# A change to a kernel

A Trainium2 kernel in Tile for eight cores. Each change is traced through the code before it is run; then its result is given, and at the end why.

## The inputs

From the reference program:

~~~python
D_MODEL = 1024
BATCH = 1
SEQ = 1024
DEPTH = 1
CTX_LEN = 256
GRID_W = 64
D_CONV = 1024
CONV_W = 3
N_HEADS = 8
DK = 64
DV = 128
D_MLSTM = N_HEADS * DV
D_FF = 4 * D_MODEL
CHUNK = 128
N_DIR = 2
N_BRANCH = 2
EPS = 1e-6
STATE_SPLITS = (N_HEADS * DK, D_MLSTM, N_DIR * N_HEADS, N_DIR * N_HEADS)
REST_SPLITS = (N_HEADS * DK, D_MLSTM, D_CONV, D_CONV, D_CONV, N_BRANCH * D_MODEL)
COL_SPLITS = STATE_SPLITS + REST_SPLITS
D_IN = sum(COL_SPLITS)
N_STATE_COLS = sum(STATE_SPLITS)
COL_OFFSETS = tuple(np.cumsum(COL_SPLITS)[:-1].tolist())
STATE_OFFSETS = tuple(np.cumsum(STATE_SPLITS)[:-1].tolist())
F_GATE_OFFSET = N_HEADS * DK + D_MLSTM + N_DIR * N_HEADS
kernel_name = "hybrid_conv_mlstm_prefix_dit"
_drawn_inputs = setup_float32
def setup_float32(seed: int = 0) -> dict:
    key = jax.random.key(0)
    ks = jax.random.split(key, 20)
    def nrm(k, shape, s):
        return jax.random.normal(k, shape, jnp.float32) * s
    b_in = nrm(ks[7], (DEPTH, D_IN), 0.02)
    b_in = b_in.at[:, F_GATE_OFFSET:F_GATE_OFFSET + N_DIR * N_HEADS].add(
        jnp.tile(jnp.linspace(3.0, 6.0, N_HEADS), N_DIR))
    return {
        "x": nrm(ks[0], (BATCH, SEQ, D_MODEL), 1.0),
        "c": nrm(ks[1], (BATCH, D_MODEL), 1.0),
        "ctx": nrm(ks[2], (BATCH, CTX_LEN, D_MODEL), 1.0),
        "c_ctx": nrm(ks[3], (D_MODEL,), 1.0),
        "w_mod": nrm(ks[4], (DEPTH, D_MODEL, 6 * D_MODEL), 0.5 * D_MODEL ** -0.5),
        "b_mod": nrm(ks[5], (DEPTH, 6 * D_MODEL), 0.02),
        "norm1_w": 1.0 + nrm(ks[6], (DEPTH, D_MODEL), 0.02),
        "w_in": nrm(ks[8], (DEPTH, D_MODEL, D_IN), D_MODEL ** -0.5),
        "b_in": b_in,
        "conv_w": nrm(ks[9], (DEPTH, CONV_W, D_CONV), 0.5),
        "mlstm_norm_w": 1.0 + nrm(ks[10], (DEPTH, D_MLSTM), 0.02),
        "w_conv_out": nrm(ks[11], (DEPTH, D_CONV, D_MODEL), D_CONV ** -0.5),
        "w_mlstm_out": nrm(ks[12], (DEPTH, D_MLSTM, D_MODEL), D_MLSTM ** -0.5),
        "w_out": nrm(ks[13], (DEPTH, D_MODEL, D_MODEL), D_MODEL ** -0.5),
        "norm2_w": 1.0 + nrm(ks[14], (DEPTH, D_MODEL), 0.02),
        "w_ff1": nrm(ks[15], (DEPTH, D_MODEL, D_FF), D_MODEL ** -0.5),
        "w_ff2": nrm(ks[16], (DEPTH, D_FF, D_MODEL), D_FF ** -0.5),
        "final_norm_w": 1.0 + nrm(ks[17], (D_MODEL,), 0.02),
    }
def setup_float32(seed=0):
    import zlib
    import numpy as np
    out = dict(_drawn_inputs(seed))
    spreads = {}
    factors = {'ctx': 24.792,
     'c_ctx': 27.344,
     'norm1_w': 6.798,
     'mlstm_norm_w': 64.0,
     'norm2_w': 48.784,
     'final_norm_w': 8.045,
     'w_mlstm_out': 3.082}
    for name, (base, spread) in spreads.items():
        noise = np.random.default_rng([zlib.crc32(name.encode()), seed]).standard_normal(out[name].shape)
        drawn = base * np.exp(spread * noise) if base else spread * noise
        out[name] = __import__('jax').numpy.asarray(drawn.astype(out[name].dtype))
    for name, factor in factors.items():
        out[name] = (out[name] * factor).astype(out[name].dtype)
    return out
def setup_inputs():
    return {k: jnp.asarray(v).astype(jnp.bfloat16) for k, v in setup_float32(0).items()}
~~~

## The kernel

This version passes the check below. Parts that the changes do not touch are left out, as marked.

~~~python
# ... lines 1 to 5 stand in the diff
ACT = mybir.ActivationFunctionType
ALU = mybir.AluOpType
P = 128
T = 1024
D = 1024
KD = 8
# ... lines 12 to 17 stand in the diff
        "conv_w": (None, None, EIGHT),
# ... lines 19 to 22 left out
def kernel(tc, ins, outs):
# ... lines 24 to 28 left out
    pid = nc.partition_id()
# ... lines 30 to 35 stand in the diff
        wp = pool("wp", 5)
        rot = pool("rot", 2)
        sm = pool("sm", 2)
        dram = es.enter_context(tc.tile_pool(name="dram", bufs=1, space=bass.MemoryType.DRAM))
        ps_mm = es.enter_context(tc.psum_pool(name="ps_mm", bufs=4))
        ps_tr = es.enter_context(tc.psum_pool(name="ps_tr", bufs=2))
        ps_sm = es.enter_context(tc.psum_pool(name="ps_sm", bufs=2))
        def mmt(shape, dt=F32, name="mm"):
            return ps_mm.tile(shape, dt, name=name, tag="mm")
        def trt(shape, dt=BF16, name="tr"):
            return ps_tr.tile(shape, dt, name=name, tag="tr")
        def smt(shape, dt=F32, name="sm"):
            return ps_sm.tile(shape, dt, name=name, tag="sm")
# ... lines 49 to 55 left out
        xst = big.tile([P, 10, D], BF16, name="xst", tag="xst")
        def load_x(i):
            src, r = (ctx, i) if i < 2 else (x, i - 2)
# ... lines 59 to 61 left out
        wmrg = big.tile([P, KD, 2, P], BF16, name="wmrg", tag="wmrg")
        wcv = big.tile([P, KD, 3, P], BF16, name="wcv", tag="wcv")
# ... lines 64 to 76 left out
        for s in range(3):
            nc.sync.dma_start(out=wcv[:, :, s, :], in_=w6[:, :, 1 + s, bass.ds(pid * P, P)])
        for s in range(2):
            nc.sync.dma_start(out=wmrg[:, :, s, :], in_=w6[:, :, 4 + s, bass.ds(pid * P, P)])
        def kview(w, half):
            return w.rearrange("(k p) n -> p k n", p=P)[:, :, half * 512:(half + 1) * 512]
        srcs = [kview(ins["w_conv_out"][0], hf) for hf in range(2)]
        srcs += [kview(ins["w_mlstm_out"][0], hf) for hf in range(2)]
# ... lines 85 to 99 stand in the diff
        xo = big.tile([P, D], BF16, name="xo")
# ... lines 101 to 107 stand in the diff
                                pattern=[[-1, P]], channel_multiplier=1)
        identb = cst.tile([P, P], BF16, name="identb")
        nc.gpsimd.tensor_copy(out=identb[:], in_=identf[:])
        onesb = cst.tile([1, P], BF16, name="onesb")
        nc.gpsimd.memset(onesb[:], 1.0)
        bm_row = cst.tile([1, 2, P], BF16, name="bm_row")
        bm_v = b_mod.rearrange("o (s d) -> o s d", d=D)
# ... lines 115 to 124 left out
        bmg = cst.tile([1, 2, P], BF16, name="bmg")
# ... lines 126 to 132 left out
        def rsqrt(dst, ss, n, scale):
            t = sm.tile([P, n], F32, name="rs_t", tag="rs_t")
            nc.gpsimd.tensor_scalar(out=t[:], in0=ss, scalar1=scale, scalar2=EPS, op0=ALU.mult, op1=ALU.add)
            nc.gpsimd.tensor_tensor(out=dst, in0=t[:], in1=halfneg[:, 0:n], op=ALU.pow)
        ps_v = trt([P, 16], BF16, name="ps_v")
        nc.tensor.transpose(ps_v[:], cv[:], identb[0:16, 0:16])
        ct = cst.tile([P, 16], F32, name="ct")
# ... lines 140 to 144 left out
        st = cst.tile([P, 2, KD], BF16, name="st")
# ... lines 146 to 156 left out
        xT = big.tile([P, KD, 1280], BF16, name="xT", tag="xT")
        ss = cst.tile([P, 10], F32, name="ss")
        rstd = cst.tile([P, 10], F32, name="rstd")
        def tok_T(i):
            tp = trt([P, KD, P], BF16, name="tp")
            for k in range(KD):
                nc.tensor.transpose(tp[:, k], xst[:, i, k * P:(k + 1) * P], identb[:])
            if i % 3 == 2:
                nc.scalar.copy(out=xT[:, :, i * P:(i + 1) * P], in_=tp[:])
            else:
# ... lines 167 to 175 stand in the diff
        nc.vector.tensor_copy(out=vt[:], in_=ps_w[:])
        nc.vector.tensor_copy(out=wr0[:, :, 256:260],
                              in_=wg[:].rearrange("p k (g h) -> p k g h", h=8)[:, :, :, bass.ds(pid, 1)].rearrange("p k g h -> p k (g h)"))
        nc.vector.tensor_copy(out=br[:, 256:260],
                              in_=bg[:].rearrange("p (g h) -> p g h", h=8)[:, :, bass.ds(pid, 1)].rearrange("p g h -> p (g h)"))
        nc.vector.tensor_scalar(out=wr0[:, :, 64:128], in0=wr0[:, :, 64:128], scalar1=0.125, scalar2=None, op0=ALU.mult)
        nc.vector.tensor_scalar(out=br[:, 64:128], in0=br[:, 64:128], scalar1=0.125, scalar2=None, op0=ALU.mult)
# ... lines 183 to 187 left out
        scl = cst.tile([P, 2, KD], F32, name="scl")
# ... lines 189 to 191 left out
        shb = cst.tile([P, 2, KD, 2], BF16, name="shb")
# ... lines 193 to 196 left out
        for a, dst, go, lo in ((1, wc, 192, 64), (0, wx, 256, 0)):
# ... lines 198 to 204 left out
        for a, lo, hi in ((1, 64, 260), (0, 0, 388)):
            pc = mmt([P, 388], name="pcb")
# ... lines 207 to 221 left out
        def proj_in(i):
# ... lines 223 to 242 left out
        def qk_T(g):
            nc.gpsimd.tensor_copy(out=zsb[:, 2 + 4 * g:6 + 4 * g, 0, 128:192], in_=zsb[:, 2 + 4 * g:6 + 4 * g, 0, 0:64])
            tq = trt([P, 2, 4, P], BF16, name="tq")
            for n in range(4):
                nc.tensor.transpose(tq[:, 0, n], zsb[:, 2 + 4 * g + n, 0, 0:128], identb[:])
            for n in range(4):
                nc.tensor.transpose(tq[:, 1, n], zsb[:, 2 + 4 * g + n, 0, 64:192], identb[:])
# ... lines 250 to 269 stand in the diff
        antif = cst.tile([P, P], F32, name="antif")
# ... lines 271 to 275 left out
        hsel = cst.tile([1, 2, P], F32, name="hsel")
# ... lines 277 to 290 stand in the diff
        nc.gpsimd.memset(MR[:], 0.0)
        MP = cst.tile([1, 2, 2, 12], F32, name="MP")
# ... lines 293 to 302 stand in the diff
                nc.tensor.matmul(pcc[:, s:s + 1], lhsT=wcv[:, k, s, :], rhs=shb[:, 0, k, 0:1], start=(k == 0), stop=(k == 7))
# ... lines 304 to 311 stand in the diff
        for lo, hi, cbt, off in ((0, 2, cbc, 192), (2, 10, cbx, 256)):
            nc.vector.tensor_add(out=G[:].rearrange("p g d i -> p (g d) i")[:, :, lo:hi], in0=gs[:].rearrange("p i g -> p g i")[:, :, lo:hi],
                                 in1=cbt[:, off:off + 4].unsqueeze(2).to_broadcast([P, 4, hi - lo]))
# ... lines 315 to 319 left out
        nc.scalar.activation(ef[:], af[:], ACT.Exp, scale=-1.0)
        lf1 = cst.tile([P, 64], F32, name="lf1")
# ... lines 322 to 387 stand in the diff
        nc.tensor.matmul(ps_g[:, 1], lhsT=ig, rhs=antif[:], start=True, stop=True)
        nc.tensor.matmul(ps_g[:, 2], lhsT=lf[:], rhs=identf[:], start=True, stop=True)
# ... lines 390 to 395 left out
        cm = cst.tile([64, P], F32, name="cm")
# ... lines 397 to 408 stand in the diff
        nc.vector.tensor_copy(out=crow[:, :, 1, 0:2], in_=pcr[:, :, 1, 0:2][:, :, ::-1])
        nc.vector.tensor_copy(out=crow[:, :, 1, 2:10], in_=pcr[:, :, 1, 2:10][:, :, ::-1])
        for d in range(2):
            nc.vector.tensor_tensor_scan(out=MP[:, 0, d, 1:11], data0=crow[:, 0, d], data1=crow[:, 1, d],
                                         initial=0.0, op0=ALU.max, op1=ALU.add)
        nc.vector.tensor_sub(out=MP[:, 1, :, 0:10], in0=MP[:, 0, :, 1:11], in1=crow[:, 1])
        nc.vector.tensor_copy(out=MR[:, :, 0, 0:10], in_=MP[:, :, 0, 0:10])
        nc.vector.tensor_copy(out=MR[:, :, 1, 0:2], in_=MP[:, :, 1, 0:2][:, :, ::-1])
# ... lines 417 to 423 stand in the diff
        for d in range(2):
            nc.tensor.matmul(ps_b[:, 128:138], lhsT=hsel[:, d], rhs=dif[:, d], start=(d == 0), stop=(d == 1))
        nc.vector.tensor_scalar(out=abm[:, 2], in0=cm[:], scalar1=ps_b[0:64, 138:139], scalar2=None, op0=ALU.max)
        abt = cst.tile([64, 3, P], F32, name="abt")
        nc.vector.tensor_copy(out=abt[0:32], in_=abm[0:32])
        nc.vector.tensor_copy(out=abt[32:64], in_=abm[32:64, :, ::-1])
# ... lines 430 to 440 stand in the diff
        Ev = E[:, 0:60].rearrange("p (q d j) -> p q d j", q=3, d=2)
        nc.vector.tensor_sub(out=Ev[:, 0], in0=cols[:, 0, :, 0:10], in1=mbv[:, 1, :, 0:10])
        nc.vector.tensor_sub(out=Ev[:, 1], in0=mbv[:, 0, :, 0:10], in1=cols[:, 2, :, 0:10])
        nc.vector.scalar_tensor_tensor(out=Ev[:, 2], in0=cols[:, 1, :, 0:10], scalar=-1.0, in1=cols[:, 2, :, 0:10], op0=ALU.mult, op1=ALU.subtract)
        nc.vector.tensor_scalar(out=Ev[:, 2], in0=Ev[:, 2], scalar1=88.0, scalar2=None, op0=ALU.min)
        nc.vector.tensor_copy(out=E[:, 60:70], in_=mb[:, 128:138])
# ... lines 447 to 466 stand in the diff
            for q in range(n):
                nc.tensor.matmul(ps_u[:, q], lhsT=kw[:, i0 + q].rearrange("p d k -> p (d k)"), rhs=zsb[:, i0 + q, 1, 0:129], start=True, stop=True)
# ... lines 469 to 482 stand in the diff
        nc.gpsimd.tensor_scalar(out=wnh[:], in0=vt[:, 19:20], scalar1=0.5, scalar2=None, op0=ALU.mult)
        tqs = trt([P, 8, P], BF16, name="tqs")
        for cc in range(8):
            nc.tensor.transpose(tqs[:, cc], qs[:, cc].rearrange("p d k -> p (d k)"), identb[:])
        qsT = big.tile([P, 8, P], BF16, name="qsT")
        nc.vector.tensor_copy(out=qsT[:], in_=tqs[:])
        Dt = big.tile([P, 8, 2, P], BF16, name="Dt", tag="wmod1")
        def dmat(cp):
            ps_d = mmt([P, 2, 2, P], name="ps_d")
            for n in range(2):
                cc = cp * 2 + n
                for d in range(2):
# ... lines 495 to 501 stand in the diff
            for n in range(4):
                nc.tensor.matmul(ps_s[:, n], lhsT=kqT[:, 4 * g + n, :], rhs=qT[:, 4 * g + n, :], start=True, stop=True)
            return ps_s
        hA = big.tile([P, 8, P], F32, name="hA", tag="rB")
# ... lines 506 to 508 left out
        def hout(cc):
            i = cc + 2
            ps_n = mmt([P, 2, 129], name="ps_n")
            nc.tensor.matmul(ps_n[:].rearrange("p d v -> p (d v)"), lhsT=qsT[:, cc], rhs=Cb[:, cc].rearrange("p d v -> p (d v)"),
                             start=True, stop=False)
            for d in range(2):
                nc.tensor.matmul(ps_n[:, d], lhsT=Dt[:, cc, d], rhs=zsb[:, i, 1, 0:129], start=False, stop=(d == 1))
            dn = sm.tile([P, 2], F32, name="dn", tag="dn")
# ... lines 517 to 522 stand in the diff
            hj = sm.tile([P, P], BF16, name="hj", tag="hj")
            nc.scalar.activation(hj[:], hA[:, cc], ACT.Square, accum_out=hss[:, cc:cc + 1])
        def hfin(g):
            sl = slice(4 * g, 4 * g + 4)
            rsqrt(hr[:, sl], hss[:, sl], 4, 1.0 / P)
            ty = trt([P, 4, P], BF16, name="ty")
            for n in range(4):
                cc = 4 * g + n
                nc.vector.scalar_tensor_tensor(out=y[:, cc], in0=hA[:, cc], scalar=hr[:, cc:cc + 1], in1=to1[:, cc, :], op0=ALU.mult, op1=ALU.mult)
# ... lines 532 to 573 stand in the diff
                for k in range(KD):
# ... lines 575 to 613 stand in the diff
        nc.vector.tensor_copy(out=mod2[:], in_=ps_2[:])
# ... lines 615 to 630 stand in the diff
            for f in range(4):
                for k in range(KD):
                    nc.tensor.matmul(pf[:, f], lhsT=wts[6 + nb][:, k, f * P:(f + 1) * P], rhs=h2T[:, k, :], start=(k == 0), stop=(k == 7))
            stream()
            rl = rot.tile([P, 512], F32, name="rl", tag="junk", bufs=1)
            pff = pf[:].rearrange("p f t -> p (f t)")
# ... lines 637 to 657 stand in the diff
~~~

## The check

Each version is built for the chip and then run in the instruction-level simulator with its race detector on. The run must end, and the outputs must be finite and agree with the reference within bounds. A version can fail by a data race, a semaphore race, a deadlock, NaN or inf, wrong values, a read of memory that it has not written, or a refusal by the build. The simulator fills memory that was never written with NaN and refuses most reads of bytes that still belong to an earlier tile. Tile gives a tile its slot at its first write; tiles of one tag take their slots in the order in which the code first writes them, while other ready work may be reordered; a deadlock over slots is found when the kernel is built. The race detector takes semaphore waits and drains, with what follows from them, as order. Queue order serves between TensorE's matmuls and transposes, except in the row-tile case below; on another engine it does not order a compute instruction's write after an earlier compute instruction's read, whatever the distance. It also counts as data races, when nothing orders them, two engines on one PSUM bank and 32-partition quadrant, reads included; two matmuls from different row tiles of one tiling mode into one bank and quadrant; and two Pool instructions in which different Q7 cores both read or both write the same 16 partitions, the cores being counted from each operand's start partition. A wait on an engine's compute instruction covers its earlier compute instructions. Most reads of SBUF or PSUM bytes last written under another tensor's name are refused, padding included.

## Change 1, to the kernel above

~~~diff
--- before.py
+++ after.py
@@ -1,5 +1,6 @@
 from contextlib import ExitStack
 from concourse import bass, mybir
+from concourse.libnrt import PhysicalAddress, get_dma_mask_from_physical, logical_to_physical_core_id
 from concourse.kernels.custom_comms.mesh import tile_mesh_allgather_device, tile_mesh_alltoall_device
 F32 = mybir.dt.float32
 BF16 = mybir.dt.bfloat16
@@ -12,6 +13,7 @@
 EPS = 1e-6
 BIG = -1.0e30
 GROUPS = [list(range(8))]
+NSLOT = 9
 EIGHT = ("core_a", "core_b", "hbm")
 def input_shard_spec():
     return {
@@ -30,6 +32,8 @@
     with ExitStack() as es:
         es.enter_context(nc.allow_non_contiguous_dma("sliced weights"))
         es.enter_context(nc.allow_low_precision("bf16 operands"))
+        ET = mybir.EngineType
+        es.enter_context(tc.manual_schedule(engines={ET.PE, ET.DVE, ET.Activation, ET.Pool, ET.SP}))
         pool = lambda name, bufs=1: es.enter_context(tc.sbuf_pool(name=name, bufs=bufs))
         cst = pool("cst")
         big = pool("big")
@@ -85,15 +89,15 @@
         srcs += [kview(ins["w_out"][0], hf) for hf in range(2)]
         srcs += [ins["w_ff1"][0].rearrange("(k p) n -> p k n", p=P)[:, :, nb * 512:(nb + 1) * 512] for nb in range(8)]
         srcs += [ins["w_ff2"][0][kq * 1024:(kq + 1) * 1024, hf * 512:(hf + 1) * 512].rearrange("(k p) n -> p k n", p=P)
-                 for kq in range(4) for hf in range(2)]
+                 for hf in range(2) for kq in range(4)]
         wts = []
-        def stream(n=1, at=None):
+        slots = [wp.tile([P, KD, 512], BF16, name=f"ws{i}", tag=f"ws{i}", bufs=1)[:] for i in range(5)]
+        def stream(n=1):
             for _ in range(n):
                 if len(wts) < len(srcs):
-                    t = wp.tile([P, KD, 512], BF16, name="wt", tag="wt") if at is None else at.pop(0)
-                    nc.sync.dma_start(out=t[:] if at is None else t, in_=srcs[len(wts)])
-                    wts.append(t if at is None else t)
-        stream(3)
+                    t = slots[len(wts) % NSLOT]
+                    nc.sync.dma_start(out=t, in_=srcs[len(wts)])
+                    wts.append(t)
         wmod2 = big.tile([P, KD, 4, P], BF16, name="wmod2", tag="wmod2")
         for s in range(4):
             nc.sync.dma_start(out=wmod2[:, :, s, :], in_=wm_v[:, :, 2 + s, bass.ds(pid * P, P)])
@@ -101,7 +105,7 @@
         nc.sync.dma_start(out=xo[:], in_=x[bass.ds(pid * P, P), :])
         fw = cst.tile([P, D], BF16, name="fw")
         nc.sync.dma_start(out=fw[:], in_=ins["final_norm_w"][:].rearrange("(o d) -> o d", o=1).to_broadcast([P, D]))
-        stream(2)
+        stream(5)
         identf = cst.tile([P, P], F32, name="identf")
         nc.gpsimd.memset(identf[:], 0.0)
         nc.gpsimd.affine_select(out=identf[:], in_=identf[:], compare_op=ALU.not_equal, fill=1.0, base=0,
@@ -167,9 +171,9 @@
                 nc.vector.tensor_copy(out=xT[:, :, i * P:(i + 1) * P], in_=tp[:])
             junk = rot.tile([P, D], BF16, name="junk", tag="junk", bufs=1)
             nc.scalar.activation(junk[:], xst[:, i, :], ACT.Square, accum_out=ss[:, i:i + 1])
-        for i in range(4):
+        for i in range(2):
             tok_T(i)
-        rsqrt(rstd[:, 0:4], ss[:, 0:4], 4, 1.0 / D)
+        rsqrt(rstd[:, 0:2], ss[:, 0:2], 2, 1.0 / D)
         ps_w = trt([P, 23], BF16, name="ps_w")
         nc.tensor.transpose(ps_w[:], vec[:], identb[0:23, 0:23])
         vt = cst.tile([P, 23], F32, name="vt")
@@ -250,20 +254,17 @@
             nc.vector.tensor_copy(out=qT[0:64, 4 * g:4 * g + 4, :], in_=tq[0:64, 0])
             nc.scalar.copy(out=kqT[:, 4 * g:4 * g + 4, :], in_=tq[:, 1])
         proj_in(0)
+        tok_T(2)
+        proj_in(1)
+        tok_T(3)
+        rsqrt(rstd[:, 2:4], ss[:, 2:4], 2, 1.0 / D)
+        proj_in(2)
         tok_T(4)
-        proj_in(1)
+        proj_in(3)
         tok_T(5)
-        proj_in(2)
+        rsqrt(rstd[:, 4:6], ss[:, 4:6], 2, 1.0 / D)
+        proj_in(4)
         tok_T(6)
-        proj_in(3)
-        tok_T(7)
-        rsqrt(rstd[:, 4:8], ss[:, 4:8], 4, 1.0 / D)
-        proj_in(4)
-        tok_T(8)
-        proj_in(5)
-        tok_T(9)
-        rsqrt(rstd[:, 8:10], ss[:, 8:10], 2, 1.0 / D)
-        proj_in(6)
         nc.gpsimd.dma_start(out=bmg[:], in_=bi_v[:, 4:6, bass.ds(pid * P, P)])
         bm2_row = cst.tile([1, 4, P], BF16, name="bm2_row")
         nc.gpsimd.dma_start(out=bm2_row[:], in_=bm_v[:, 2:6, bass.ds(pid * P, P)])
@@ -277,14 +278,16 @@
         nc.gpsimd.memset(hsel[:], 0.0)
         nc.gpsimd.memset(hsel[:, 0, 0:64], 1.0)
         nc.gpsimd.memset(hsel[:, 1, 64:128], 1.0)
-        negib = cst.tile([64, 64], BF16, name="negib")
-        nc.gpsimd.tensor_scalar(out=negib[:], in0=identf[0:64, 0:64], scalar1=-1.0, scalar2=None, op0=ALU.mult)
+        negib = cst.tile([P, 64], BF16, name="negib")
+        nc.gpsimd.tensor_scalar(out=negib[:], in0=identf[:, 0:64], scalar1=-1.0, scalar2=None, op0=ALU.mult)
         mask = cst.tile([P, 2, P], BF16, name="mask")
         nc.gpsimd.memset(mask[:], 0.0)
         nc.gpsimd.affine_select(out=mask[:, 0], in_=mask[:, 0], compare_op=ALU.is_ge, fill=BIG, base=0,
                                 pattern=[[1, P]], channel_multiplier=-1)
         nc.gpsimd.affine_select(out=mask[:, 1], in_=mask[:, 1], compare_op=ALU.is_ge, fill=BIG, base=0,
                                 pattern=[[-1, P]], channel_multiplier=1)
+        Mb = cst.tile([P, 3, P], BF16, name="Mb")
+        nc.gpsimd.memset(Mb[:], 0.0)
         G = cst.tile([P, 2, 2, 32], F32, name="G")
         nc.gpsimd.memset(G[:], 0.0)
         MR = cst.tile([1, 2, 2, 32], F32, name="MR")
@@ -293,10 +296,19 @@
         nc.gpsimd.memset(MP[:], 0.0)
         Cb = big.tile([P, 8, 2, 129], BF16, name="Cb")
         nc.gpsimd.memset(Cb[:], 0.0)
+        proj_in(5)
+        tok_T(7)
+        rsqrt(rstd[:, 6:8], ss[:, 6:8], 2, 1.0 / D)
+        qk_T(0)
+        proj_in(6)
+        tok_T(8)
         proj_in(7)
-        qk_T(0)
+        tok_T(9)
+        rsqrt(rstd[:, 8:10], ss[:, 8:10], 2, 1.0 / D)
+        wl1 = big.tile([P, 2, KD, 640], BF16, name="wl1", tag="xst")
+        slots += [wl1[:, 0, :, 0:512], wl1[:, 1, :, 0:512]]
+        stream(2)
         proj_in(8)
-        proj_in(9)
         pcc = smt([P, 3], name="pcc")
         for s in range(3):
             for k in range(KD):
@@ -304,8 +316,59 @@
         cc3 = cst.tile([P, 3], F32, name="cc3")
         nc.vector.tensor_add(out=cc3[:], in0=pcc[:], in1=vt[:, 20:23])
         for k in range(KD):
-            eng = nc.gpsimd if k % 2 else nc.vector
-            eng.tensor_scalar(out=wcv[:, k], in0=wcv[:, k], scalar1=scl[:, 0, k:k + 1], scalar2=None, op0=ALU.mult)
+            nc.vector.tensor_scalar(out=wcv[:, k], in0=wcv[:, k], scalar1=scl[:, 0, k:k + 1], scalar2=None, op0=ALU.mult)
+        snd_ag = big.tile([P, 8, 3, P], BF16, name="snd_ag")
+        rcv_ag = big.tile([P, 8, 3, P], BF16, name="rcv_ag")
+        rB = big.tile([P, 2, 512], F32, name="rB", tag="rB")
+        conv_ps = {}
+        def rstd_rows(hh):
+            pr = mmt([P, 4, P], name="pr")
+            for n in range(4):
+                for v in range(2):
+                    nc.tensor.matmul(pr[:, n], lhsT=rh[:, v, hh * 4 + n:hh * 4 + n + 1].to_broadcast([P, P]), rhs=identb[:],
+                                     start=(v == 0), stop=(v == 1))
+            nc.scalar.copy(out=rB[:, hh], in_=pr[:].rearrange("p n t -> p (n t)"))
+        def conv_mm(hh, s):
+            pc = mmt([P, 512], name="pc")
+            for k in range(KD):
+                nc.tensor.matmul(pc[:], lhsT=wcv[:, k, s, :], rhs=xT[:, k, 256 + hh * 512:256 + hh * 512 + 512], start=(k == 0), stop=(k == 7))
+            t = rot.tile([P, 512], BF16, name="ct", tag=f"ct{s}")
+            nc.vector.tensor_mul(out=t[:], in0=pc[:], in1=rB[:, hh])
+            conv_ps[hh, s] = t
+        def conv_fin(hh):
+            gcs = rot.tile([P, 512], BF16, name="gcs", tag="gcs", bufs=1)
+            nc.scalar.activation(gcs[:], conv_ps[hh, 1][:], ACT.Identity, bias=cc3[:, 1:2])
+            u = rot.tile([P, 8, 64], BF16, name="u", tag="u", bufs=1)
+            nc.vector.scalar_tensor_tensor(out=u[:].rearrange("p r w -> p (r w)"), in0=conv_ps[hh, 0][:], scalar=cc3[:, 0:1], in1=gcs[:],
+                                           op0=ALU.add, op1=ALU.mult)
+            a2 = rot.tile([P, 8, 64], F32, name="a2", tag="junk", bufs=1)
+            nc.scalar.activation(a2[:], u[:], ACT.Copy, scale=vt[:, 17:18])
+            nc.vector.scalar_tensor_tensor(out=a2[:, :, 1:64], in0=u[:, :, 0:63], scalar=vt[:, 16:17], in1=a2[:, :, 1:64], op0=ALU.mult, op1=ALU.add)
+            nc.vector.scalar_tensor_tensor(out=a2[:, :, 0:63], in0=u[:, :, 1:64], scalar=vt[:, 18:19], in1=a2[:, :, 0:63], op0=ALU.mult, op1=ALU.add)
+            gbs = rot.tile([P, 512], BF16, name="gbs", tag="gbs", bufs=1)
+            nc.scalar.activation(gbs[:], conv_ps[hh, 2][:], ACT.Identity, bias=cc3[:, 2:3])
+            nc.gpsimd.tensor_mul(out=snd_ag[:, hh * 4:(hh + 1) * 4, 0, :], in0=gbs[:].rearrange("p (s t) -> p s t", t=P),
+                                 in1=a2[:].rearrange("p (s r) w -> p s (r w)", s=4))
+        def merge_const():
+            pm = mmt([P, 256], name="pm")
+            for k in range(KD):
+                nc.tensor.matmul(pm[:], lhsT=shb[:, 0, k, 0:1].to_broadcast([P, P]), rhs=wmrg[:, k].rearrange("p s d -> p (s d)"), start=(k == 0), stop=False)
+            nc.tensor.matmul(pm[:], lhsT=onesb[:], rhs=bmg[:].rearrange("o s d -> o (s d)"), start=False, stop=True)
+            t = cst.tile([P, 256], F32, name="cbm")
+            nc.scalar.copy(out=t[:], in_=pm[:])
+            for k in range(KD):
+                nc.vector.tensor_scalar(out=wmrg[:, k], in0=wmrg[:, k], scalar1=scl[:, 0, k:k + 1], scalar2=None, op0=ALU.mult)
+            return t
+        def merge_mm(cc):
+            pg = mmt([P, 256], name="pg")
+            for k in range(KD):
+                nc.tensor.matmul(pg[:], lhsT=xT[:, k, (cc + 2) * P:(cc + 3) * P], rhs=wmrg[:, k].rearrange("p s d -> p (s d)"),
+                                 start=(k == 0), stop=(k == 7))
+            t = sm.tile([P, 256], F32, name="mg", tag="mg")
+            nc.vector.scalar_tensor_tensor(out=t[:], in0=pg[:], scalar=rstd[:, cc + 2:cc + 3], in1=cbm[:], op0=ALU.mult, op1=ALU.add)
+            nc.scalar.activation(snd_ag[:, cc, 1:3].rearrange("p s d -> p (s d)"), t[:], ACT.Tanh, scale=0.5)
+        cbm = merge_const()
+        proj_in(9)
         gs = cst.tile([P, 10, 4], F32, name="gs")
         nc.vector.tensor_add(out=gs[:], in0=graw[:, :, 0:4], in1=graw[:, :, 4:8])
         nc.vector.tensor_mul(out=gs[:], in0=gs[:], in1=rstd[:].unsqueeze(2).to_broadcast([P, 10, 4]))
@@ -322,66 +385,13 @@
         nc.scalar.activation(lf1[:], ef[:], ACT.Ln, bias=1.0)
         lf = cst.tile([P, 64], F32, name="lf")
         nc.vector.scalar_tensor_tensor(out=lf[:], in0=fg, scalar=0.0, in1=lf1[:], op0=ALU.min, op1=ALU.subtract)
-        snd_a = big.tile([P, 8, P], BF16, name="snd_a")
-        rcv_a = big.tile([P, 8, P], BF16, name="rcv_a")
-        snd_g = big.tile([P, 8, 2, P], BF16, name="snd_g")
-        rcv_g = big.tile([P, 8, 2, P], BF16, name="rcv_g")
+        qk_T(1)
         rh = cst.tile([P, 2, 8], BF16, name="rh")
         nc.vector.tensor_copy(out=rh[:, 0], in_=rstd[:, 2:10])
         nc.vector.tensor_sub(out=rh[:, 1], in0=rstd[:, 2:10], in1=rh[:, 0])
-        rB = big.tile([P, 2, 512], F32, name="rB", tag="rB")
-        conv_ps = {}
-        def rstd_rows(hh):
-            pr = mmt([P, 4, P], name="pr")
-            for n in range(4):
-                for v in range(2):
-                    nc.tensor.matmul(pr[:, n], lhsT=rh[:, v, hh * 4 + n:hh * 4 + n + 1].to_broadcast([P, P]), rhs=identb[:],
-                                     start=(v == 0), stop=(v == 1))
-            nc.scalar.copy(out=rB[:, hh], in_=pr[:].rearrange("p n t -> p (n t)"))
-        def conv_mm(hh, s):
-            pc = mmt([P, 512], name="pc")
-            for k in range(KD):
-                nc.tensor.matmul(pc[:], lhsT=wcv[:, k, s, :], rhs=xT[:, k, 256 + hh * 512:256 + hh * 512 + 512], start=(k == 0), stop=(k == 7))
-            t = rot.tile([P, 512], BF16, name="ct", tag=f"ct{s}")
-            nc.vector.tensor_mul(out=t[:], in0=pc[:], in1=rB[:, hh])
-            conv_ps[hh, s] = t
-        def conv_fin(hh):
-            gcs = rot.tile([P, 512], BF16, name="gcs", tag="gcs", bufs=1)
-            nc.scalar.activation(gcs[:], conv_ps[hh, 1][:], ACT.Identity, bias=cc3[:, 1:2])
-            u = rot.tile([P, 8, 64], BF16, name="u", tag="u", bufs=1)
-            nc.vector.scalar_tensor_tensor(out=u[:].rearrange("p r w -> p (r w)"), in0=conv_ps[hh, 0][:], scalar=cc3[:, 0:1], in1=gcs[:],
-                                           op0=ALU.add, op1=ALU.mult)
-            a2 = rot.tile([P, 8, 64], F32, name="a2", tag="junk", bufs=1)
-            nc.scalar.activation(a2[:], u[:], ACT.Copy, scale=vt[:, 17:18])
-            nc.vector.scalar_tensor_tensor(out=a2[:, :, 1:64], in0=u[:, :, 0:63], scalar=vt[:, 16:17], in1=a2[:, :, 1:64], op0=ALU.mult, op1=ALU.add)
-            nc.vector.scalar_tensor_tensor(out=a2[:, :, 0:63], in0=u[:, :, 1:64], scalar=vt[:, 18:19], in1=a2[:, :, 0:63], op0=ALU.mult, op1=ALU.add)
-            gbs = rot.tile([P, 512], BF16, name="gbs", tag="gbs", bufs=1)
-            nc.scalar.activation(gbs[:], conv_ps[hh, 2][:], ACT.Identity, bias=cc3[:, 2:3])
-            nc.gpsimd.tensor_mul(out=snd_a[:, hh * 4:(hh + 1) * 4, :].rearrange("p s t -> p (s t)"), in0=gbs[:],
-                                 in1=a2[:].rearrange("p r w -> p (r w)"))
-        def merge_const():
-            pm = mmt([P, 256], name="pm")
-            for k in range(KD):
-                nc.tensor.matmul(pm[:], lhsT=shb[:, 0, k, 0:1].to_broadcast([P, P]), rhs=wmrg[:, k].rearrange("p s d -> p (s d)"), start=(k == 0), stop=False)
-            nc.tensor.matmul(pm[:], lhsT=onesb[:], rhs=bmg[:].rearrange("o s d -> o (s d)"), start=False, stop=True)
-            t = cst.tile([P, 256], F32, name="cbm")
-            nc.scalar.copy(out=t[:], in_=pm[:])
-            for k in range(KD):
-                nc.gpsimd.tensor_scalar(out=wmrg[:, k], in0=wmrg[:, k], scalar1=scl[:, 0, k:k + 1], scalar2=None, op0=ALU.mult)
-            return t
-        def merge_mm(cc):
-            pg = mmt([P, 256], name="pg")
-            for k in range(KD):
-                nc.tensor.matmul(pg[:], lhsT=xT[:, k, (cc + 2) * P:(cc + 3) * P], rhs=wmrg[:, k].rearrange("p s d -> p (s d)"),
-                                 start=(k == 0), stop=(k == 7))
-            t = sm.tile([P, 256], F32, name="mg", tag="mg")
-            nc.vector.scalar_tensor_tensor(out=t[:], in0=pg[:], scalar=rstd[:, cc + 2:cc + 3], in1=cbm[:], op0=ALU.mult, op1=ALU.add)
-            nc.scalar.activation(snd_g[:, cc].rearrange("p s d -> p (s d)"), t[:], ACT.Tanh, scale=0.5)
         rstd_rows(0)
-        cbm = merge_const()
-        qk_T(1)
+        rstd_rows(1)
         conv_mm(0, 0)
-        conv_mm(0, 1)
         ig = G[:, 0].rearrange("p d j -> p (d j)")
         ps_g = smt([64, 4, P], name="ps_g")
         nc.tensor.matmul(ps_g[:, 0], lhsT=ig, rhs=identf[:], start=True, stop=True)
@@ -397,12 +407,10 @@
         nc.vector.tensor_tensor_scan(out=abm[:, 1], data0=onesf[:], data1=rows[:, 1], initial=0.0, op0=ALU.mult, op1=ALU.add)
         nc.vector.tensor_sub(out=abm[:, 0], in0=rows[:, 0], in1=abm[:, 1])
         nc.vector.tensor_tensor_scan(out=cm[:], data0=abm[:, 0], data1=abm[:, 0], initial=BIG, op0=ALU.max, op1=ALU.max)
-        conv_mm(0, 2)
-        rstd_rows(1)
+        conv_mm(0, 1)
         ps_c = smt([1, 2, 64], name="ps_c")
         nc.tensor.matmul(ps_c[:, 0], lhsT=cm[:, 127:128], rhs=identf[0:64, 0:64], start=True, stop=True)
         nc.tensor.matmul(ps_c[:, 1], lhsT=abm[:, 1, 127:128], rhs=identf[0:64, 0:64], start=True, stop=True)
-        conv_mm(1, 0)
         crow = cst.tile([1, 2, 2, 10], F32, name="crow")
         pcr = ps_c[:].rearrange("o s (d j) -> o s d j", d=2)
         nc.vector.tensor_copy(out=crow[:, :, 0, :], in_=pcr[:, :, 0, 0:10])
@@ -417,7 +425,7 @@
         nc.vector.tensor_copy(out=MR[:, :, 1, 2:10], in_=MP[:, :, 1, 2:10][:, :, ::-1])
         dif = cst.tile([1, 2, 10], F32, name="dif")
         nc.vector.tensor_sub(out=dif[:], in0=MP[:, 0, :, 0:10], in1=MP[:, 1, :, 0:10])
-        conv_mm(1, 1)
+        conv_mm(0, 2)
         ps_b = smt([P, 139], name="ps_b")
         nc.tensor.matmul(ps_b[:, 0:128], lhsT=onesf[0:1, :], rhs=MR[:].rearrange("o s d j -> o (s d j)"), start=True, stop=True)
         nc.tensor.matmul(ps_b[0:64, 138:139], lhsT=MR[:, 0].rearrange("o d j -> o (d j)"), rhs=onesf[0:1, 0:1], start=True, stop=True)
@@ -430,11 +438,10 @@
         mb = cst.tile([P, 138], F32, name="mb")
         nc.scalar.copy(out=mb[:], in_=ps_b[:, 0:138])
         mbv = mb[:, 0:128].rearrange("p (s d j) -> p s d j", s=2, d=2)
-        conv_mm(1, 2)
+        conv_mm(1, 0)
         ps_k = smt([P, 3, 64], name="ps_k")
         for q in range(3):
             nc.tensor.matmul(ps_k[:, q], lhsT=abt[:, q], rhs=identf[0:64, 0:64], start=True, stop=True)
-        merge_mm(0)
         cols = cst.tile([P, 3, 2, 32], F32, name="cols")
         nc.scalar.copy(out=cols[:].rearrange("p q d j -> p q (d j)"), in_=ps_k[:])
         E = cst.tile([P, 70], F32, name="E")
@@ -447,20 +454,20 @@
         EX = cst.tile([P, 70], F32, name="EX")
         nc.scalar.activation(EX[:], E[:], ACT.Exp)
         EXv = EX[:, 0:60].rearrange("p (q d j) -> p q d j", q=3, d=2)
-        Mb = cst.tile([64, 3, P], BF16, name="Mb")
         Mr = cst.tile([64, 2, P], F32, name="Mr")
-        nc.gpsimd.tensor_copy(out=Mb[:, 0], in_=abt[:, 2])
-        nc.gpsimd.tensor_sub(out=Mr[:, 0], in0=abt[:, 2], in1=Mb[:, 0])
-        nc.gpsimd.tensor_copy(out=Mb[:, 1], in_=Mr[:, 0])
-        nc.gpsimd.tensor_sub(out=Mb[:, 2], in0=Mr[:, 0], in1=Mb[:, 1])
+        nc.gpsimd.tensor_copy(out=Mb[0:64, 0], in_=abt[:, 2])
+        nc.gpsimd.tensor_sub(out=Mr[:, 0], in0=abt[:, 2], in1=Mb[0:64, 0])
+        nc.gpsimd.tensor_copy(out=Mb[0:64, 1], in_=Mr[:, 0])
+        nc.gpsimd.tensor_sub(out=Mb[0:64, 2], in0=Mr[:, 0], in1=Mb[0:64, 1])
         kw = big.tile([P, 1600], BF16, name="kw", tag="wc")[:, 0:1280].rearrange("p (i d k) -> p i d k", i=10, d=2)
         nc.vector.tensor_mul(out=kw, in0=zsb[:, :, 0, 64:128].unsqueeze(2).to_broadcast([P, 10, 2, 64]),
                              in1=EXv[:, 0].rearrange("p d j -> p j d").unsqueeze(3).to_broadcast([P, 10, 2, 64]))
         qs = big.tile([P, 8, 2, 64], BF16, name="qs", tag="qs")
         nc.gpsimd.tensor_mul(out=qs[:], in0=zsb[:, 2:10, 0, 0:64].unsqueeze(2).to_broadcast([P, 8, 2, 64]),
                              in1=EXv[:, 1, :, 2:10].rearrange("p d j -> p j d").unsqueeze(3).to_broadcast([P, 8, 2, 64]))
+        conv_mm(1, 1)
         conv_fin(0)
-        merge_mm(1)
+        conv_mm(1, 2)
         U = big.tile([P, 1536], F32, name="U", tag="wcv")[:, 0:1290].rearrange("p (j v) -> p j v", v=129)
         for i0, n in ((0, 2), (2, 3), (5, 3), (8, 2)):
             ps_u = smt([P, 3, 129], name="ps_u")
@@ -469,14 +476,27 @@
             nc.scalar.copy(out=U[0:64, i0:i0 + n, :], in_=ps_u[0:64, 0:n])
             p1 = 0 if i0 == 0 else 12 - i0 - n
             nc.scalar.copy(out=U[64:128, p1:p1 + n, :][:, ::-1, :], in_=ps_u[64:128, 0:n])
-        merge_mm(2)
         for j in range(1, 9):
             nc.vector.scalar_tensor_tensor(out=U[:, j], in0=U[:, j - 1], scalar=EX[:, 60 + j:61 + j], in1=U[:, j], op0=ALU.mult, op1=ALU.add)
         nc.gpsimd.tensor_copy(out=Cb[0:64, :, 0, :], in_=U[0:64, 1:9, :])
         nc.scalar.copy(out=Cb[64:128, :, 1, :], in_=U[64:128, 1:9, :][:, ::-1, :])
-        conv_fin(1)
-        for cc in range(3, 6):
+        for cc in range(8):
             merge_mm(cc)
+            if cc == 1:
+                conv_fin(1)
+        tile_mesh_alltoall_device(tc, rcv_ag[:].rearrange("p r s d -> p r (s d)"), snd_ag[:].rearrange("p r s d -> p r (s d)"), replica_groups=GROUPS)
+        wl2 = big.tile([P, 2, KD, 640], BF16, name="wl2", tag="xT")
+        slots += [wl2[:, 0, :, 0:512], wl2[:, 1, :, 0:512]]
+        stream(2)
+        ps_m2 = smt([1, 512], name="ps_m2")
+        for k in range(KD):
+            nc.tensor.matmul(ps_m2[:], lhsT=st[:, 0, k:k + 1], rhs=wmod2[:, k].rearrange("p s d -> p (s d)"),
+                             start=(k == 0), stop=False)
+        nc.tensor.matmul(ps_m2[:], lhsT=onesb[:, 0:1], rhs=bm2_row[:].rearrange("o s d -> o (s d)"), start=False, stop=True)
+        m2s = cst.tile([1, 512], F32, name="m2s")
+        nc.vector.tensor_copy(out=m2s[:], in_=ps_m2[:])
+        m2d = dram.tile([8, 4, P], F32, name="m2d")
+        tile_mesh_allgather_device(tc, m2d[:].rearrange("r s p -> r (s p)"), m2s[:], "R a f -> S (R a) f", replica_groups=GROUPS)
         snd_b = big.tile([P, 8, P], BF16, name="snd_b")
         rcv_b = big.tile([P, 8, P], BF16, name="rcv_b")
         wnh = cst.tile([P, 1], F32, name="wnh")
@@ -495,7 +515,7 @@
                     nc.tensor.matmul(ps_d[:, n, d], lhsT=identb[:], rhs=mask[:, d, :], start=True, stop=False)
                     r = d * 32 + cc + 2
                     for v in range(3):
-                        nc.tensor.matmul(ps_d[:, n, d], lhsT=negib[:, r:r + 1].to_broadcast([64, P]), rhs=Mb[:, v, :], start=False, stop=(v == 2))
+                        nc.tensor.matmul(ps_d[:, n, d], lhsT=negib[:, r:r + 1].to_broadcast([P, P]), rhs=Mb[:, v, :], start=False, stop=(v == 2))
                     nc.scalar.activation(Dt[:, cc, d], ps_d[:, n, d], ACT.Exp, bias=cols[:, 0, d, cc + 2:cc + 3])
         def smat(g):
             ps_s = smt([P, 4, P], name="ps_s")
@@ -517,6 +537,8 @@
             nc.vector.scalar_tensor_tensor(out=dn[:], in0=ps_n[:, :, 128], scalar=-1.0, in1=EXv[:, 2, :, i], op0=ALU.mult, op1=ALU.max)
             nc.vector.tensor_max(out=dn[:], in0=dn[:], in1=ps_n[:, :, 128])
             nc.vector.reciprocal(out=dn[:], in_=dn[:])
+            return ps_n, dn
+        def hout2(cc, ps_n, dn):
             hf = sm.tile([P, P], F32, name="hf", tag="hf")
             nc.scalar.mul(out=hf[:], in_=ps_n[:, 0, 0:128], mul=dn[:, 0:1])
             nc.vector.scalar_tensor_tensor(out=hA[:, cc], in0=ps_n[:, 1, 0:128], scalar=dn[:, 1:2], in1=hf[:], op0=ALU.mult, op1=ALU.add)
@@ -532,42 +554,34 @@
                 nc.tensor.transpose(ty[:, n], y[:, cc], identb[:])
             nc.scalar.mul(out=snd_b[:, sl, :], in_=ty[:], mul=wnh[:])
         nc.gpsimd.tensor_scalar(out=to1[:], in0=to1[:], scalar1=1.0, scalar2=None, op0=ALU.add)
-        for g in range(2):
-            ps_s = smat(g)
-            for cp in (2 * g, 2 * g + 1):
-                dmat(cp)
-                nc.vector.tensor_mul(out=Dt[:, 2 * cp:2 * cp + 2], in0=Dt[:, 2 * cp:2 * cp + 2],
-                                     in1=ps_s[:, 2 * (cp % 2):2 * (cp % 2) + 2].unsqueeze(2).to_broadcast([P, 2, 2, P]))
-            if g == 0:
-                merge_mm(6)
-                merge_mm(7)
-                tile_mesh_alltoall_device(tc, rcv_a[:], snd_a[:], replica_groups=GROUPS)
-                tile_mesh_alltoall_device(tc, rcv_g[:].rearrange("p r s d -> p r (s d)"), snd_g[:].rearrange("p r s d -> p r (s d)"), replica_groups=GROUPS)
-            for n in range(4):
-                hout(4 * g + n)
-            if g == 1:
+        def dpair(cp, ps_s):
+            dmat(cp)
+            nc.vector.tensor_mul(out=Dt[:, 2 * cp:2 * cp + 2], in0=Dt[:, 2 * cp:2 * cp + 2],
+                                 in1=ps_s[:, 2 * (cp % 2):2 * (cp % 2) + 2].unsqueeze(2).to_broadcast([P, 2, 2, P]))
+        ps_s0 = smat(0)
+        dpair(0, ps_s0)
+        ps_s1 = smat(1)
+        dpair(1, ps_s0)
+        held = None
+        for cc in range(8):
+            got = (cc,) + hout(cc)
+            if cc in (1, 3):
+                dpair(2 + cc // 2, ps_s1)
+            if held:
+                hout2(*held)
+            if cc == 5:
                 hfin(0)
+            held = got
+        hout2(*held)
         hfin(1)
         tile_mesh_alltoall_device(tc, rcv_b[:], snd_b[:], replica_groups=GROUPS)
-        for tag in ("xst", "xT"):
-            wl = big.tile([P, 2, KD, 640], BF16, name="wl" + tag, tag=tag)
-            stream(2, [wl[:, 0, :, 0:512], wl[:, 1, :, 0:512]])
-        ps_m2 = smt([1, 512], name="ps_m2")
-        for k in range(KD):
-            nc.tensor.matmul(ps_m2[:], lhsT=st[:, 0, k:k + 1], rhs=wmod2[:, k].rearrange("p s d -> p (s d)"),
-                             start=(k == 0), stop=False)
-        nc.tensor.matmul(ps_m2[:], lhsT=onesb[:, 0:1], rhs=bm2_row[:].rearrange("o s d -> o (s d)"), start=False, stop=True)
-        m2s = cst.tile([1, 512], F32, name="m2s")
-        nc.vector.tensor_copy(out=m2s[:], in_=ps_m2[:])
-        m2d = dram.tile([8, 4, P], F32, name="m2d")
-        tile_mesh_allgather_device(tc, m2d[:].rearrange("r s p -> r (s p)"), m2s[:], "R a f -> S (R a) f", replica_groups=GROUPS)
         g12 = big.tile([P, 2, KD, P], F32, name="g12", tag="zsb")
-        nc.scalar.dma_start(out=g12[:, 0], in_=m2d[:, 0, :].unsqueeze(0).to_broadcast([P, KD, P]))
-        nc.scalar.dma_start(out=g12[:, 1], in_=m2d[:, 3, :].unsqueeze(0).to_broadcast([P, KD, P]))
+        nc.gpsimd.dma_start(out=g12[:, 0], in_=m2d[:, 0, :].unsqueeze(0).to_broadcast([P, KD, P]))
+        nc.gpsimd.dma_start(out=g12[:, 1], in_=m2d[:, 3, :].unsqueeze(0).to_broadcast([P, KD, P]))
         m2r = cst.tile([16, P], F32, name="m2r")
-        nc.scalar.dma_start(out=m2r[0:8, :], in_=m2d[:, 1, :])
-        nc.scalar.dma_start(out=m2r[8:16, :], in_=m2d[:, 2, :])
-        def proj(lhsT_of, w0, name):
+        nc.gpsimd.dma_start(out=m2r[0:8, :], in_=m2d[:, 1, :])
+        nc.gpsimd.dma_start(out=m2r[8:16, :], in_=m2d[:, 2, :])
+        def proj(lhsT_of, w0, name, after=None):
             pss = []
             for half in range(2):
                 ps = mmt([P, 512], name=name)
@@ -575,39 +589,44 @@
                     nc.tensor.matmul(ps[:], lhsT=lhsT_of(k), rhs=wts[w0 + half][:, k, :], start=(k == 0), stop=(k == 7))
                 pss.append(ps)
                 stream()
+                if after:
+                    after(half, ps)
             return pss
         m = big.tile([P, D], BF16, name="m", tag="m2")
-        pa = proj(lambda k: rcv_a[:, k, :], 0, "psY")
         ma = big.tile([P, 12, P], F32, name="ma", tag="wcv")[:, 0:8]
-        for hf in range(2):
-            nc.vector.scalar_tensor_tensor(out=ma[:, hf * 4:hf * 4 + 4, :], in0=rcv_g[:, hf * 4:hf * 4 + 4, 0, :], scalar=1.0,
-                                           in1=pa[hf][:].rearrange("p (r d) -> p r d", d=P), op0=ALU.add, op1=ALU.mult)
-        pb = proj(lambda k: rcv_b[:, k, :], 2, "psY")
         mbt = big.tile([P, 1552], F32, name="mbt", tag="wr0")[:, 0:1024].rearrange("p (r d) -> p r d", d=P)
-        for hf in range(2):
-            nc.vector.scalar_tensor_tensor(out=mbt[:, hf * 4:hf * 4 + 4, :], in0=rcv_g[:, hf * 4:hf * 4 + 4, 1, :], scalar=1.0,
-                                           in1=pb[hf][:].rearrange("p (r d) -> p r d", d=P), op0=ALU.add, op1=ALU.mult)
+        mT = big.tile([P, KD, P], BF16, name="mT", tag="T2")
+        def gate_a(hf, ps):
+            nc.vector.scalar_tensor_tensor(out=ma[:, hf * 4:hf * 4 + 4, :], in0=rcv_ag[:, hf * 4:hf * 4 + 4, 1, :], scalar=1.0,
+                                           in1=ps[:].rearrange("p (r d) -> p r d", d=P), op0=ALU.add, op1=ALU.mult)
+        def gate_b(hf, ps):
+            nc.vector.scalar_tensor_tensor(out=mbt[:, hf * 4:hf * 4 + 4, :], in0=rcv_ag[:, hf * 4:hf * 4 + 4, 2, :], scalar=1.0,
+                                           in1=ps[:].rearrange("p (r d) -> p r d", d=P), op0=ALU.add, op1=ALU.mult)
             nc.vector.tensor_add(out=m[:, hf * 512:(hf + 1) * 512], in0=ma[:, hf * 4:hf * 4 + 4, :].rearrange("p r d -> p (r d)"),
                                  in1=mbt[:, hf * 4:hf * 4 + 4, :].rearrange("p r d -> p (r d)"))
-        mT = big.tile([P, KD, P], BF16, name="mT", tag="T2")
-        tm = trt([P, KD, P], BF16, name="tm")
-        for k in range(KD):
-            nc.tensor.transpose(tm[:, k], m[:, k * P:(k + 1) * P], identb[:])
-        nc.vector.tensor_scalar(out=mT[:], in0=tm[:], scalar1=0.5, scalar2=None, op0=ALU.mult)
-        po = proj(lambda k: mT[:, k, :], 4, "psO")
+        proj(lambda k: rcv_ag[:, k, 0, :], 0, "psY", gate_a)
+        proj(lambda k: rcv_b[:, k, :], 2, "psY", gate_b)
+        for hf in range(2):
+            tm = trt([P, 4, P], BF16, name="tm")
+            for k in range(4):
+                nc.tensor.transpose(tm[:, k], m[:, (hf * 4 + k) * P:(hf * 4 + k + 1) * P], identb[:])
+            nc.scalar.activation(mT[:, hf * 4:hf * 4 + 4], tm[:], ACT.Copy, scale=0.5)
         x1 = big.tile([P, D], F32, name="x1", tag="wmod1")
-        for hf in range(2):
+        s4 = cst.tile([P, 4], F32, name="s4")
+        def res1(hf, ps):
             sl = slice(hf * 512, hf * 512 + 512)
-            nc.vector.tensor_mul(out=x1[:, sl], in0=po[hf][:], in1=g12[:, 0].rearrange("p k d -> p (k d)")[:, sl])
+            nc.vector.tensor_mul(out=x1[:, sl], in0=ps[:], in1=g12[:, 0].rearrange("p k d -> p (k d)")[:, sl])
             nc.vector.tensor_add(out=x1[:, sl], in0=x1[:, sl], in1=xo[:, sl])
-        def row_rstd(src, name):
             junk = rot.tile([P, D], BF16, name="junk", tag="junk", bufs=1)
-            ss = sm.tile([P, 1], F32, name=name + "s")
-            nc.scalar.activation(junk[:], src, ACT.Square, accum_out=ss[:])
+            nc.scalar.activation(junk[:, 0:512], x1[:, sl], ACT.Square, accum_out=s4[:, hf:hf + 1])
+        def row_rstd(c0, name):
+            sq = sm.tile([P, 1], F32, name=name + "s")
+            nc.gpsimd.tensor_add(out=sq[:], in0=s4[:, c0:c0 + 1], in1=s4[:, c0 + 1:c0 + 2])
             r = sm.tile([P, 1], F32, name=name)
-            rsqrt(r[:], ss[:], 1, 1.0 / D)
+            rsqrt(r[:], sq[:], 1, 1.0 / D)
             return r
-        r2 = row_rstd(x1[:], "r2")
+        proj(lambda k: mT[:, k, :], 4, "psO", res1)
+        r2 = row_rstd(0, "r2")
         ps_2 = smt([P, 16], name="ps_2")
         nc.tensor.matmul(ps_2[:], lhsT=m2r[:], rhs=identf[0:16, 0:16], start=True, stop=True)
         mod2 = cst.tile([P, 16], F32, name="mod2")
@@ -615,16 +634,19 @@
         s2 = cst.tile([P, 8], F32, name="s2")
         nc.vector.scalar_tensor_tensor(out=s2[:], in0=mod2[:, 8:16], scalar=1.0, in1=vt[:, 8:16], op0=ALU.add, op1=ALU.mult)
         xn2 = big.tile([P, D], BF16, name="xn2", tag="m2")
-        nc.vector.tensor_scalar(out=xn2[:], in0=x1[:], scalar1=r2[:], scalar2=None, op0=ALU.mult)
+        nc.scalar.mul(out=xn2[:, 0:512], in_=x1[:, 0:512], mul=r2[:])
+        nc.vector.tensor_scalar(out=xn2[:, 512:1024], in0=x1[:, 512:1024], scalar1=r2[:], scalar2=None, op0=ALU.mult)
         h2T = big.tile([P, KD, P], BF16, name="h2T", tag="T2")
-        th2 = trt([P, KD, P], BF16, name="th2")
-        for k in range(KD):
-            nc.tensor.transpose(th2[:, k], xn2[:, k * P:(k + 1) * P], identb[:])
-        for k in range(KD):
-            if k % 2:
-                nc.vector.tensor_scalar(out=h2T[:, k], in0=th2[:, k], scalar1=s2[:, k:k + 1], scalar2=mod2[:, k:k + 1], op0=ALU.mult, op1=ALU.add)
-            else:
-                nc.scalar.activation(h2T[:, k], th2[:, k], ACT.Identity, scale=s2[:, k:k + 1], bias=mod2[:, k:k + 1])
+        for hf in range(2):
+            th2 = trt([P, 4, P], BF16, name="th2")
+            for k in range(4):
+                nc.tensor.transpose(th2[:, k], xn2[:, (hf * 4 + k) * P:(hf * 4 + k + 1) * P], identb[:])
+            for k in range(4):
+                kk = hf * 4 + k
+                if k != 1:
+                    nc.vector.tensor_scalar(out=h2T[:, kk], in0=th2[:, k], scalar1=s2[:, kk:kk + 1], scalar2=mod2[:, kk:kk + 1], op0=ALU.mult, op1=ALU.add)
+                else:
+                    nc.scalar.activation(h2T[:, kk], th2[:, k], ACT.Identity, scale=s2[:, kk:kk + 1], bias=mod2[:, kk:kk + 1])
         uT = big.tile([P, 32, P], BF16, name="uT", tag="wmod2")
         for nb in range(8):
             pf = mmt([P, 4, P], name="pf")
@@ -637,21 +659,42 @@
             nc.scalar.activation(rl[:], pff, ACT.Relu)
             nc.vector.scalar_tensor_tensor(out=uT[:, nb * 4:nb * 4 + 4, :].rearrange("p f t -> p (f t)"), in0=pff, scalar=0.0, in1=rl[:],
                                            op0=ALU.max, op1=ALU.mult)
-        pz = [mmt([P, 512], name="pz") for _ in range(2)]
-        for kq in range(4):
-            for hf in range(2):
+        x2 = big.tile([P, D], F32, name="x2", tag="wmrg")
+        fin = big.tile([P, D], BF16, name="fin", tag="m2")
+        xw = big.tile([P, 1024], F32, name="xw", tag="rB")[:, 0:512]
+        for hf in range(2):
+            sl = slice(hf * 512, hf * 512 + 512)
+            pz = mmt([P, 512], name="pz")
+            for kq in range(4):
                 for k in range(KD):
-                    nc.tensor.matmul(pz[hf][:], lhsT=uT[:, kq * 8 + k, :], rhs=wts[14 + kq * 2 + hf][:, k, :], start=(kq == 0 and k == 0),
+                    nc.tensor.matmul(pz[:], lhsT=uT[:, kq * 8 + k, :], rhs=wts[14 + hf * 4 + kq][:, k, :], start=(kq == 0 and k == 0),
                                      stop=(kq == 3 and k == 7))
                 stream()
-        x2 = big.tile([P, D], F32, name="x2", tag="wmrg")
-        for hf in range(2):
-            sl = slice(hf * 512, hf * 512 + 512)
-            nc.vector.tensor_mul(out=x2[:, sl], in0=pz[hf][:], in1=g12[:, 1].rearrange("p k d -> p (k d)")[:, sl])
+            nc.vector.tensor_mul(out=x2[:, sl], in0=pz[:], in1=g12[:, 1].rearrange("p k d -> p (k d)")[:, sl])
             nc.vector.tensor_add(out=x2[:, sl], in0=x2[:, sl], in1=x1[:, sl])
-        r3 = row_rstd(x2[:], "r3")
-        fin = big.tile([P, D], BF16, name="fin", tag="m2")
-        nc.vector.scalar_tensor_tensor(out=fin[:], in0=x2[:], scalar=r3[:], in1=fw[:], op0=ALU.mult, op1=ALU.mult)
+            junk = rot.tile([P, D], BF16, name="junk", tag="junk", bufs=1)
+            nc.scalar.activation(junk[:, 0:512], x2[:, sl], ACT.Square, accum_out=s4[:, 2 + hf:3 + hf])
+            if hf == 0:
+                nc.vector.tensor_mul(out=xw, in0=x2[:, sl], in1=fw[:, sl])
+        r3 = row_rstd(2, "r3")
+        nc.scalar.mul(out=fin[:, 0:512], in_=xw, mul=r3[:])
+        nc.vector.scalar_tensor_tensor(out=fin[:, 512:1024], in0=x2[:, 512:1024], scalar=r3[:], in1=fw[:, 512:1024], op0=ALU.mult, op1=ALU.mult)
         every = big.tile([P, 10, D], BF16, name="every", tag="xT")[:, 0:8]
-        tile_mesh_allgather_device(tc, every, fin[:], "R p f -> S p R f", replica_groups=GROUPS)
-        nc.sync.dma_start(out=out[0].rearrange("(r p) d -> p r d", p=P), in_=every)
+        out_v = out[0].rearrange("(r p) d -> p r d", p=P)
+        with tc.collective(replica_groups=GROUPS, shared_outs=[every], sems=1) as cc:
+            (recv,) = cc.sems
+            phys = [logical_to_physical_core_id(lg, 0, trn_type="TRN2") for lg in range(8)]
+            n_in = sum(bin(get_dma_mask_from_physical(p, phys[0])).count("1") for p in phys[1:])
+            for arm in tc.SwitchCoreId([ET.Pool], n=512):
+                rank = arm.logical % 8
+                if rank:
+                    src = int(arm) % 128
+                    dst = logical_to_physical_core_id(arm.logical - rank, arm.node_id_4, trn_type="TRN2")
+                    pa = PhysicalAddress.from_phys(dst, node_id=arm.node_id_4)
+                    mask = get_dma_mask_from_physical(src, dst)
+                    cc.remote_dma(every[:, rank, :], fin[:], remote_sem=recv, pid=pa.pnc, routing_id=pa.rid, dma_engine_mask=mask)
+                else:
+                    cc.wait_entry_barrier(synchronizes=[every])
+                    cc.wait_inc(recv, n_in, acquire=[every])
+        nc.sync.dma_start(out=out_v[:, 1:8], in_=every[:, 1:8])
+        nc.scalar.dma_start(out=out_v[:, 0], in_=fin[:])
~~~

### Trace

1. Hunks in order.
- Imports gain `PhysicalAddress` and two core-id helpers; `NSLOT = 9`; `tc.manual_schedule` over five engines.
- `srcs` for `w_ff2` is reordered to `hf`, then `kq`. The `wt` tag becomes five one-buffer tags `ws0..ws4`. `stream` uses `slots[len(wts) % NSLOT]`, called as `stream(5)`, then 2, then 2.
- `tok_T`, `proj_in` and `rsqrt` are interleaved two tokens at a time.
- `negib` and `Mb` grow to 128 partitions.
- `wl1` (tag `xst`) moves early; the conv and merge helpers move up; `snd_a`/`snd_g` become `snd_ag`/`rcv_ag`.
- The first exchange, `wl2` (tag `xT`) and the `m2d` gather move before the attention output.
- `hout` splits into `hout`/`hout2`, with `dpair`.
- `proj` gets a callback; `mT`, `h2T` and the norms are done in halves; `s4` is new.
- The tail: per-half `pz`, `xw` (tag `rB`), `fin`, and a hand-written collective into `every` (tag `xT`), then two output DMAs.

2. Weight slots. `stream(5)` fills slots 0..4, `wl1` gives 5 and 6, `wl2` gives 7 and 8, so `len(wts)` is 9 when `proj` starts. After `proj` has used `wts[0]`, `stream()` writes `wts[9]` into slot 0; after `wts[c]` it writes `wts[c+9]` into slot c%9, always the one just read. Six `proj` calls reach 15. FF1's first seven calls reach 22 = 2+2+2+8+8, and the eighth does nothing. FF2 reads `wts[14 + hf * 4 + kq]`, matching the new `srcs` order: the first is 14 (hf 0, kq 0), a middle one 18 (hf 1, kq 0), the last 21. The indices agree.

3. Do the reused tags hold anything still needed? `wl1` is 2·8·640·2 = 20480 B and `xst` is 10·1024·2 = 20480 B. `tok_T(9)`, the last reader of `xst`, precedes `stream(2)`. `wl2` is 20480 B against `xT`'s 8·1280·2. The last `xT` reader is `merge_mm(7)`, ahead of its stream. Only columns 0:512 of each 640 are written, and only those are read by matmul. No deadlock on the SP queue is visible there.

4. Token order. `proj_in(0)` and `proj_in(1)` follow `rstd[:, 0:2]`; `proj_in(2)` follows the 2:4 call; `proj_in(4)` and `proj_in(5)` follow 4:6; `proj_in(6)` and `proj_in(7)` follow 6:8; `proj_in(8)` and `proj_in(9)` follow 8:10. `qk_T(0)` reads zsb 2..5 after `proj_in(5)`; `qk_T(1)` reads 6..9 after `proj_in(9)`. `rh` is assigned before `rstd_rows(0)`, and `cbm` before the first `merge_mm`. The body of `proj_in` is left out.

5. `negib` is `-identf[:, 0:64]`, zero on partitions 64..127. `Mb` is memset on all 128 and its lower 64 rows filled later, so the K=128 matmul adds zeros. The column index r is at most 32+9 = 41, below 64.

6. PSUM rotation. At `hout(cc)` the `mm` tag (4 buffers) holds `ps_n` of cc-1 and cc plus one `ps_d`: three. `sm` (2 buffers) holds `ps_s0` and `ps_s1`, with no other `smt` until `ps_2`. `dn` of cc takes the slot of cc-2, whose `hout2` ran in trip cc-1. `dpair(2)` runs at cc=1 and `dpair(3)` at cc=3, ahead of `hout(4)` and `hout(6)`. `hfin(0)` at cc=5 follows `hout2(4)`, so rows 0..3 of `hA` exist. No slot cycle appears.

7. Conv and merge. `a2` rearranged `p (s r) w -> p s (r w)` with s=4 is [P,4,128], as is the `snd_ag` slice. All slots of `snd_ag` along s (0, then 1:3) are written for all eight cc before the exchange. The Pool operands are in SBUF, so the rule in the Trainium skill's PSUM page that GpSimd cannot touch PSUM is kept. New `mT` reads of PSUM are on ScalarE, which may read it.

8. Tail halves. `s4` columns 0, 1, 2, 3 are each written through `accum_out` before `row_rstd(0)` and `row_rstd(2)`. `xw` follows `hA` in tag `rB`; `fin` follows `xn2` in `m2`. `fin` is filled in both halves before its sends.

9. The collective. Every core traces `every` on tag `xT`. For `rank` nonzero the arm issues `cc.remote_dma(every[:, rank, :], fin[:], ...)` with `dst` computed from `arm.logical - rank`, which is core 0. So rank 1 writes block 1 of core 0, rank 4 block 4, rank 7 block 7. Core 0 runs `cc.wait_inc(recv, n_in, acquire=[every])`, with `n_in` summing the seven senders' engine masks. Core 0's blocks 1..7 are therefore filled, and block 0 comes from `fin`. Does a sender wait until core 0 has finished reading `wl2` in the same bytes? `wait_entry_barrier` is printed only in core 0's arm; whether `remote_dma` waits for the peer's ready signal inside is not printed, so this stays open and is not used as the finding.

10. Who writes `every` on cores 1..7? The old `tile_mesh_allgather_device(tc, every, fin[:], ...)` filled all eight blocks on every core. The new arms send to core 0 alone; no line sends to another core, and no local copy fills it. Yet outside the `with`, with no branch on rank, stands `nc.sync.dma_start(out=out_v[:, 1:8], in_=every[:, 1:8])`. It runs on all eight cores. Blocks 1..7 cover bytes 2048..16383 of the slot. On core 3, for example, those bytes last held `wl2`'s weights (`wts[7]`, `[8]`, `[16]`, `[17]`) and, in the unstreamed 512:640 columns, old `xT` data. They were written under other names, never under `every`.

11. Does any line close that? `shared_outs=[every]` may tell the scheduler that the collective writes the tile, but puts no bytes there on cores 1..7. The senders' arm has no `wait_inc` either, and nothing arrives for it. The check refuses most reads of bytes last written under another tensor's name. Were it allowed, `out` on cores 1..7 would hold weights, which matters only if those copies are compared; the output spec is left out.

12. Weighing. The slot, order, PSUM and shape checks in steps 2 to 8 close. The unread entry barrier of step 9 is a possible race on core 0. The read of `every[:, 1:8]` on seven cores, where nothing wrote it, is certain on every schedule. The forecast is a refused stale read in the final output DMA. The chief doubt is whether that read is refused on cores whose output may go unused.

Verdict before the run: it reads memory that it has not written, or goes out of bounds (chance of passing: 30 in 100).

### Result

The version read memory that it had not written, or went out of bounds.

~~~text
concourse.bass_interp.WorkerFailure: Worker process crashed during simulation: 2 (exit code 1), 3 (exit code 1), 4 (exit code 1), 6 (exit code 1), 7 (exit code 1), 8 (exit code 1)
Worker 2 raised RuntimeError: Attempt to read data for sbuf tensor every_1842 (id: 207) accessed memory that's potentially conflicting with
- xT_236 (line 161, id: 36)
- wl2_1051 (line 488, id: 136)
(The other workers' errors are in this exception's `raised`, and on stderr.)
~~~

## Why change 1 failed

Another version passed the same check. Against the failing version:

~~~diff
--- before.py
+++ after.py
@@ -696,5 +696,6 @@
                 else:
                     cc.wait_entry_barrier(synchronizes=[every])
                     cc.wait_inc(recv, n_in, acquire=[every])
-        nc.sync.dma_start(out=out_v[:, 1:8], in_=every[:, 1:8])
-        nc.scalar.dma_start(out=out_v[:, 0], in_=fin[:])
+        with tc.If(pid == 0):
+            nc.sync.dma_start(out=out_v[:, 1:8], in_=every[:, 1:8])
+            nc.scalar.dma_start(out=out_v[:, 0], in_=fin[:])
~~~

The tail's only senders aim at the group's first core: `dst` comes from `arm.logical - rank`, and `cc.remote_dma(every[:, rank, :], fin[:], ...)` stands in the `if rank:` arm. So blocks 1 to 7 of `every` fill on rank 0 alone. The old all-gather filled all blocks on every core.

Yet `nc.sync.dma_start(out=out_v[:, 1:8], in_=every[:, 1:8])` stood outside every branch. On a nonzero rank it read a tile whose bytes were last written as `xT` and `wl2`, which share tag `xT`. The message names exactly those two. The deciding rule, from the check's text, is that most reads of SBUF or PSUM bytes last written under another tensor's name are refused, as this one was.

The wait cannot supply data: `cc.wait_inc` only announces a count, and the join pads arms that announce less.

The repair's `with tc.If(pid == 0):` lets only the receiver read. That cures the fault: other ranks hold no gathered result, and their `out_v[:, 0]` would have received their own `fin`.

On a chip the seven cores would store leftover weights and `xT` data in `out`. Whether that spoils the result depends on who owns or shares `out`, which is left out; not run.

The trace in hindsight. The forecast was right, by the real cause. Step 10 decided it: sends go to core 0 only, while the output DMA runs on all ranks.

Two false statements. Step 2: "Six `proj` calls reach 15"; there are three calls, each streaming twice, so six streams reach 15. Step 10: the bytes "last held" `wts[7]` and `wts[8]`; slots 7 and 8 last held `wts[16]` and `wts[17]`.

The result settles step 12's doubt: the read is refused on cores whose output the passing version never writes. Step 9's open entry barrier rested on unprinted behaviour; the passing version keeps those lines, so the check accepts them. Steps 4 and 11 noted left-out lines.

To carry over. When an all-gather is replaced by sends to one rank, check that every later read of the gathered buffer is confined to that rank, because a declared wait fills no bytes on the others.
